# Attention window mask moved from the tensor engine to a vector add on PSUM scores, with a per-layer mask tile; reordered evacuation of the final output

A Trainium2 kernel in Tile, reviewed for correctness before it was run.

## The reference

~~~python
import jax, jax.numpy as jnp
from jax import lax
import numpy as np
D_MODEL = 2048
BATCH = 1
SEQ = 256
DEPTH = 2
CTX_LEN = 256
GRID_W = 64
CHUNK = 128
EPS = 1e-6
A_HEADS = 4
A_DIM = 128
A_WIDTH = A_HEADS * A_DIM
B_HEADS = 8
B_KV_HEADS = 2
HEAD_DIM = 128
B_GROUP = B_HEADS // B_KV_HEADS
B_WIDTH = B_HEADS * HEAD_DIM
B_KV_WIDTH = B_KV_HEADS * HEAD_DIM
WINDOW = 128
ROPE_THETA = 10000.0
ROPE_FREQS = HEAD_DIM // 4
C_GROUPS = 4
C_DIM = 128
C_WIDTH = C_GROUPS * C_DIM
MIX_WIDTH = A_WIDTH + B_WIDTH + C_WIDTH
SPLIT_SIZES = (A_WIDTH, A_WIDTH, A_WIDTH, B_WIDTH, B_KV_WIDTH, B_KV_WIDTH, B_WIDTH, C_WIDTH, C_WIDTH)
IN_COLS = 3 * A_WIDTH + 2 * B_WIDTH + 2 * B_KV_WIDTH + 2 * C_WIDTH
NEG_INF = -1e30
kernel_name = "hybrid_gmlp_swa_fnet_diffusion_trunk"
def rmsnorm(x, g):
    xf = x.astype(jnp.float32)
    y = xf * lax.rsqrt(jnp.mean(xf * xf, axis=-1, keepdims=True) + EPS)
    return (y * g.astype(jnp.float32)).astype(x.dtype)
def split_cols(proj):
    idx, acc = [], 0
    for s in SPLIT_SIZES[:-1]:
        acc += s
        idx.append(acc)
    return jnp.split(proj, idx, axis=-1)
def rope_tables(row, col):
    freqs = ROPE_THETA ** (-jnp.arange(ROPE_FREQS, dtype=jnp.float32) / ROPE_FREQS)
    ang = jnp.stack([row.astype(jnp.float32)[:, None] * freqs,
                     col.astype(jnp.float32)[:, None] * freqs], axis=1)
    ang = jnp.broadcast_to(ang[:, :, None, :], (ang.shape[0], 2, 2, ROPE_FREQS))
    ang = ang.reshape(ang.shape[0], HEAD_DIM)
    return jnp.cos(ang), jnp.sin(ang)
def rope_2d(x, cos, sin):
    shp = x.shape
    xf = x.astype(jnp.float32).reshape(*shp[:-1], 2, 2, ROPE_FREQS)
    rot = jnp.stack([-xf[..., 1, :], xf[..., 0, :]], axis=-2).reshape(shp)
    out = xf.reshape(shp) * cos[None, :, None, :] + rot * sin[None, :, None, :]
    return out.astype(x.dtype)
def chunk_gmlp(u, v, g_sgu, w_s, b_s):
    bsz, t, _ = v.shape
    nc = t // CHUNK
    vn = rmsnorm(v, g_sgu).reshape(bsz, nc, CHUNK, A_HEADS, A_DIM)
    mixed = jnp.einsum('hpq,bcqhd->bcphd', w_s, vn) + b_s.T[None, None, :, :, None]
    return u * mixed.reshape(bsz, t, A_WIDTH)
def fourier_mix(xc, w_f, b_f):
    bsz, t, _ = xc.shape
    xg = xc.reshape(bsz, t, C_GROUPS, C_DIM).astype(jnp.float32)
    y = jnp.fft.fft2(xg, axes=(1, 3), norm='ortho').real.astype(xc.dtype)
    y = jnp.einsum('btgc,gcd->btgd', y, w_f) + b_f
    return y.reshape(bsz, t, C_WIDTH)
def sink_column(sink, shape_prefix):
    s = sink.astype(jnp.float32).reshape(B_KV_HEADS, B_GROUP)
    return jnp.broadcast_to(s[:, :, None, None], shape_prefix + (1,))
def window_attention(q, k, v, k_ctx, v_ctx, sink):
    bsz, s, _, dh = q.shape
    nb = s // CHUNK
    scale = dh ** -0.5
    pad = ((0, 0), (CHUNK, CHUNK), (0, 0), (0, 0))
    kp = jnp.pad(k, pad).reshape(bsz, nb + 2, CHUNK, B_KV_HEADS, dh)
    vp = jnp.pad(v, pad).reshape(bsz, nb + 2, CHUNK, B_KV_HEADS, dh)
    kw = jnp.concatenate([kp[:, :-2], kp[:, 1:-1], kp[:, 2:]], axis=2)
    vw = jnp.concatenate([vp[:, :-2], vp[:, 1:-1], vp[:, 2:]], axis=2)
    qb = q.reshape(bsz, nb, CHUNK, B_KV_HEADS, B_GROUP, dh)
    s_loc = jnp.einsum('bnqkgd,bnjkd->bnkgqj', qb, kw).astype(jnp.float32) * scale
    s_ctx = jnp.einsum('bnqkgd,bmkd->bnkgqm', qb, k_ctx).astype(jnp.float32) * scale
    a = jnp.arange(CHUNK)[:, None]
    j = jnp.arange(3 * CHUNK)[None, :]
    blk = jnp.arange(nb)[:, None, None]
    key_pos = blk * CHUNK - CHUNK + j
    mask = (jnp.abs(j - CHUNK - a) <= WINDOW)[None] & (key_pos >= 0) & (key_pos < s)
    s_loc = jnp.where(mask[None, :, None, None], s_loc, NEG_INF)
    sk = sink_column(sink, (bsz, nb, B_KV_HEADS, B_GROUP, CHUNK))
    n_ctx = k_ctx.shape[1]
    p = jax.nn.softmax(jnp.concatenate([sk, s_ctx, s_loc], axis=-1), axis=-1)
    p_ctx = p[..., 1:1 + n_ctx].astype(v.dtype)
    p_loc = p[..., 1 + n_ctx:].astype(v.dtype)
    o = (jnp.einsum('bnkgqm,bmkd->bnqkgd', p_ctx, v_ctx)
         + jnp.einsum('bnkgqj,bnjkd->bnqkgd', p_loc, vw))
    return o.reshape(bsz, s, B_WIDTH)
def context_attention(q, k, v, sink):
    bsz, n, _, dh = q.shape
    qg = q.reshape(bsz, n, B_KV_HEADS, B_GROUP, dh)
    s = jnp.einsum('blkgd,bmkd->bkglm', qg, k).astype(jnp.float32) * (dh ** -0.5)
    sk = sink_column(sink, (bsz, B_KV_HEADS, B_GROUP, n))
    p = jax.nn.softmax(jnp.concatenate([sk, s], axis=-1), axis=-1)[..., 1:].astype(v.dtype)
    o = jnp.einsum('bkglm,bmkd->blkgd', p, v)
    return o.reshape(bsz, n, B_WIDTH)
def mixer_branches(proj, attn_fn, g_sgu, w_s, b_s, w_f, b_f):
    a_u, a_v, a_g, b_q, b_k, b_v, b_g, c_x, c_g = split_cols(proj)
    y_a = chunk_gmlp(jax.nn.gelu(a_u), jax.nn.gelu(a_v), g_sgu, w_s, b_s) * jax.nn.silu(a_g)
    y_b = attn_fn(b_q, b_k, b_v) * jax.nn.silu(b_g)
    y_c = fourier_mix(c_x, w_f, b_f) * jax.nn.silu(c_g)
    return jnp.concatenate([y_a, y_b, y_c], axis=-1)
def heads(t, n_heads):
    return t.reshape(t.shape[0], t.shape[1], n_heads, HEAD_DIM)
def setup_inputs(seed: int = 0) -> dict:
    key = jax.random.key(seed)
    ks = jax.random.split(key, 20)
    nrm = jax.random.normal
    f32 = jnp.float32
    return {
        "x": nrm(ks[0], (BATCH, SEQ, D_MODEL), f32),
        "c": nrm(ks[1], (BATCH, D_MODEL), f32),
        "ctx": nrm(ks[2], (BATCH, CTX_LEN, D_MODEL), f32),
        "c_ctx": nrm(ks[3], (D_MODEL,), f32),
        "w_mod": nrm(ks[4], (DEPTH, D_MODEL, 3 * D_MODEL), f32) * D_MODEL ** -0.5,
        "b_mod": nrm(ks[5], (DEPTH, 3 * D_MODEL), f32) * 0.01,
        "g_pre": 1.0 + 0.01 * nrm(ks[6], (DEPTH, D_MODEL), f32),
        "g_post": 1.0 + 0.01 * nrm(ks[7], (DEPTH, D_MODEL), f32),
        "w_in": nrm(ks[8], (DEPTH, D_MODEL, IN_COLS), f32) * D_MODEL ** -0.5,
        "w_out": nrm(ks[9], (DEPTH, MIX_WIDTH, D_MODEL), f32) * MIX_WIDTH ** -0.5,
        "g_sgu": 1.0 + 0.01 * nrm(ks[10], (DEPTH, A_WIDTH), f32),
        "w_sgu": nrm(ks[11], (DEPTH, A_HEADS, CHUNK, CHUNK), f32) * CHUNK ** -0.5,
        "b_sgu": nrm(ks[12], (DEPTH, A_HEADS, CHUNK), f32) * 0.01,
        "sink": nrm(ks[13], (DEPTH, B_HEADS), f32) * 0.5,
        "w_fourier": nrm(ks[14], (DEPTH, C_GROUPS, C_DIM, C_DIM), f32) * C_DIM ** -0.5,
        "b_fourier": nrm(ks[15], (DEPTH, C_GROUPS, C_DIM), f32) * 0.01,
    }
def reference(x, c, ctx, c_ctx, w_mod, b_mod, g_pre, g_post, w_in, w_out,
              g_sgu, w_sgu, b_sgu, sink, w_fourier, b_fourier):
    s = x.shape[1]
    rows = s // GRID_W
    row = jnp.repeat(jnp.arange(rows), GRID_W)
    col = jnp.tile(jnp.arange(GRID_W), rows)
    cos, sin = rope_tables(row, col)
    silu_c = jax.nn.silu(c)
    silu_cc = jax.nn.silu(c_ctx)
    for l in range(DEPTH):
        last = l == DEPTH - 1
        shift, scale, gate = jnp.split(silu_c @ w_mod[l] + b_mod[l], 3, axis=-1)
        shift_c, scale_c, gate_c = jnp.split(silu_cc @ w_mod[l] + b_mod[l], 3, axis=-1)
        h = rmsnorm(x, g_pre[l]) * (1.0 + scale[:, None]) + shift[:, None]
        h_c = rmsnorm(ctx, g_pre[l]) * (1.0 + scale_c) + shift_c
        proj = h @ w_in[l]
        proj_c = h_c @ w_in[l]
        pc = split_cols(proj_c)
        k_ctx = heads(pc[4], B_KV_HEADS)
        v_ctx = heads(pc[5], B_KV_HEADS)
        sink_l = sink[l]
        def latent_attn(bq, bk, bv):
            q = rope_2d(heads(bq, B_HEADS), cos, sin)
            k = rope_2d(heads(bk, B_KV_HEADS), cos, sin)
            return window_attention(q, k, heads(bv, B_KV_HEADS), k_ctx, v_ctx, sink_l)
        y = mixer_branches(proj, latent_attn, g_sgu[l], w_sgu[l], b_sgu[l],
                           w_fourier[l], b_fourier[l])
        y = rmsnorm(y @ w_out[l], g_post[l])
        x_new = x + gate[:, None] * y
        if not last:
            def ctx_attn(bq, bk, bv):
                return context_attention(heads(bq, B_HEADS), heads(bk, B_KV_HEADS),
                                         heads(bv, B_KV_HEADS), sink_l)
            y_c = mixer_branches(proj_c, ctx_attn, g_sgu[l], w_sgu[l], b_sgu[l],
                                 w_fourier[l], b_fourier[l])
            y_c = rmsnorm(y_c @ w_out[l], g_post[l])
            ctx = ctx + gate_c * y_c
        x = x_new
    return x
_drawn_inputs = setup_inputs
def setup_inputs(seed=0):
    import zlib
    import numpy as np
    out = dict(_drawn_inputs(seed))
    spreads = {}
    factors = {'b_mod': 3.051,
     'g_pre': 5.301,
     'g_post': 7.411,
     'g_sgu': 8.0,
     'b_sgu': 8.0,
     'sink': 8.0,
     'b_fourier': 8.0}
    for name, (base, spread) in spreads.items():
        noise = np.random.default_rng([zlib.crc32(name.encode()), seed]).standard_normal(out[name].shape)
        drawn = base * np.exp(spread * noise) if base else spread * noise
        out[name] = __import__('jax').numpy.asarray(drawn.astype(out[name].dtype))
    for name, factor in factors.items():
        out[name] = (out[name] * factor).astype(out[name].dtype)
    return out
~~~

## The kernel before

This version passed the check below.

Parts that the change does not touch are left out, as marked.

~~~python
from contextlib import ExitStack
import concourse.bass as bass
import concourse.tile as tile
from concourse import mybir
from concourse._compat import with_exitstack
F32 = mybir.dt.float32
F32R = mybir.dt.float32r
BF16 = mybir.dt.bfloat16
AF = mybir.ActivationFunctionType
ALU = mybir.AluOpType
P = 128
D = 2048
KT = D // P
S = 256
T = 2 * S
EPS = 1e-6
SCALE = 128 ** -0.5
NEG = -1e30
ORDER = [0, 1, 2, 3, 12, 13, 14, 15, 4, 5, 6, 7, 8, 9, 10, 11]
PAIRS, ALONE = [0], list(range(KT))
COL = dict(au=0, av=512, ag=1024, q=1536, k=2560, v=2816, bg=3072, cx=4096, cg=4608)
def units():
# ... lines 23 to 34 left out
UNITS = units()
UIDX = {}
for _i, _u in enumerate(UNITS):
    UIDX.setdefault(_u[0], []).append(_i)
CONST = [("ident", 128), ("sel", 2), ("selq", 32), ("cos", 256), ("sin", 256), ("cc", 128), ("sc", 128),
# ... lines 40 to 44 left out
NCONST = _o
NFIRST = 162
NKEEP = COFF["m0"][0]
VEC = [("bmod", 48), ("gpre", 16), ("gpost", 16), ("gsgu", 4), ("bf", 4)]
# ... lines 49 to 52 left out
NVEC = _o
@with_exitstack
def trunk_kernel(ctx: ExitStack, tc: tile.TileContext, xT, xhalf, cT, wss, wsl, wmod, win, wout0, wout1, const, vec, rows,
                 wmat, bs, sink, out):
    nc = tc.nc
    V, A, G, PE, DMA = nc.vector, nc.scalar, nc.gpsimd, nc.tensor, nc.sync
    pool = ctx.enter_context(tc.tile_pool(name="sb", bufs=1))
    psum = ctx.enter_context(tc.tile_pool(name="ps", bufs=1, space=bass.MemoryType.PSUM))
    W2K = 7
    cnt = [0]
    def sb(shape, dt, tag, bufs=1):
        cnt[0] += 1
        return pool.tile(shape, dt, tag=tag, bufs=bufs, name=f"{tag}_{cnt[0]}")
    def w2k(shape, dt=F32):
        return sb(shape, dt, "w2k", W2K)
    def mm_ps(name="mm"):
        cnt[0] += 1
        return psum.tile([P, 512], F32, tag="mm", bufs=6, name=f"ps_{name}_{cnt[0]}")
    def ms_ps(name="ms"):
        cnt[0] += 1
        return psum.tile([P, 512], F32, tag="ms", bufs=2, name=f"ps_{name}_{cnt[0]}")
# ... lines 74 to 228 left out
    LAG = 400
    YF = 4.0, 6.0
    YS = [4.0, 8.0], [8.5, 4.5]
    YM = [(13.0, 3.0), (3.0, 0.0)]
    RATE = dict(au0=2, cx0=2.2, ag0=2.2, cg0=2.2, k0=2, v0=2, q0=1.8, bg0=2.2, out0=2.8,
                k1=2.5, v1=2.5, q1=1, bg1=0.3, out1=1.4)
    NEAR = [0] * 14 + [1, 2, 3]
    LOADS = [1, 2, 0, 2, 1, 1, 1, 1, 1, 0, 2, 0, 1, 1, 1, 0]
    SPLITS = [1, 1, 0, 2, 0, 1, 1, 1, 1, 1, 0, 2, 0, 1, 1, 1]
    MIDDLE, EARLY = 3, 4
    LOWC = 60
    YT = 3.0
    GATES = {2: 0, 14: 1}, {7: 2}, {12: 3}, {}
    YG = 3.0
    YH = 2.0
    LATE = 12
    YX, YR, YB1 = [4.9, 2.2], 0.5, 1.2
    YC, YE = 1.5, 5.0
    YX1 = 12.0
    YQ, YA, YB = [5.5, 6.0], [10.0, 8.0], [3.8, 4.0]
# ... lines 249 to 274 left out
    HELD = 3
    NHI, NLO, NRAW = 4, 4, 3
    TAIL = [(("hl0 hl1", 1), ("hl2 hl3", 1)), (("hl4 hl5", 1), ("hl6 hl7", 1)),
            (("mraw", 2), ("mraw", 2)), (("macc", 1), ("ws bsb", 1)),
            (("yo8 yo9", 1), ("yo10 yo11", 1)), (("yo12 yo13", 1), ("yo14 yo15", 1))]
    TAILRAW = ["hl8 hl9", "hl10 hl11", "hl12 hl13", "hl14 hl15"]
    AU2 = [(("hh12 hl12", 1), ("hh13 hl13", 1)), (("yo4 yo5", 1), ("yo6 yo7", 1))]
    BACK = 8
    class Stream:
        AHEAD = 3
# ... lines 285 to 322 left out
        def emitting(self, cut=1024):
# ... lines 324 to 331 left out
            for i in range(0, 1024, cut):
# ... lines 333 to 339 left out
                yield
                with ExitStack() as after:
                    if n in self.under:
                        after.enter_context(tc.issue_after(self.under[n].ins))
# ... lines 344 to 356 left out
    W = Stream()
    def mm3(ps, st, mv, start, stop):
        PE.matmul(ps, st[0], mv[0], start=start, stop=False)
        PE.matmul(ps, st[0], mv[1], start=False, stop=False)
        PE.matmul(ps, st[1], mv[0], start=False, stop=stop)
    def part(w, c):
        def of(t):
            if not isinstance(t, list):
# ... lines 365 to 367 left out
        return of(w[0]), of(w[1])
    split = {}
    def split_into(hi, lo, src):
        A.copy(hi, src)
        V.tensor_tensor(out=lo, in0=src, in1=hi.bitcast(F32), op=ALU.subtract)
        return hi, lo
# ... lines 374 to 376 left out
    def rstd_cols(sums, n, dim):
        t = sb([P, 4], F32, "rs_a", 2)
        state["sum"] = V.tensor_scalar(out=t[:, :n], in0=sums, scalar1=1.0 / dim, scalar2=EPS, op0=ALU.mult,
                                       op1=ALU.add)
        r = sb([P, 4], F32, "rs_b", 2)
        state["pow"] = G.tensor_tensor(out=r[:, :n], in0=t[:, :n], in1=mhalf[:, :n], op=ALU.pow)
        return r
    def col_sums(ps, q, n, start=True, stop=True):
        if start:
            PE.matmul(ps[:, 0:n], ones, zero4[:, 0:n], start=True, stop=False)
        for j in range(n):
            PE.matmul(ps[:, j:j + 1], q[:, j * P:(j + 1) * P], ones[:, 0:1], start=False, stop=stop and j == n - 1)
    wz = sb([P, T], BF16, "join", 2)
    def warm(ps, n):
        for _ in range(n):
            PE.matmul(ps, wz[:, 0:P], wz, start=True, stop=True)
    def bcast(r, n):
        ps = ms_ps("rb")
        for j in range(n):
            PE.matmul(ps[:, j * P:(j + 1) * P], r[:, j:j + 1].to_broadcast([P, P]), ident, start=True, stop=True)
        return ps
    hh = [None] * KT
# ... lines 399 to 408 left out
    def make_h(l, k, rb, streams, between=()):
        if streams[0] == 0:
            new_h(k)
        t = w2k([P, T])
        for s in streams:
            sl = slice(s * S, (s + 1) * S)
            rsl = slice((s - streams[0]) * S, (s - streams[0] + 1) * S)
            V.scalar_tensor_tensor(out=t[:, sl], in0=yo[k][:, sl], scalar=gs[l][:, k, s:s + 1],
                                   in1=rb[:, rsl], op0=ALU.mult, op1=ALU.mult)
        for s in streams:
            sl = slice(s * S, (s + 1) * S)
# ... lines 420 to 427 left out
    def add_sq(acc, src, sl, first):
        if first:
            A.activation(acc[:, sl], src, AF.Square)
        else:
            q = w2k([P, T])
            A.activation(q[:, sl], src, AF.Square)
            V.tensor_tensor(out=acc[:, sl], in0=acc[:, sl], in1=q[:, sl], op=ALU.add)
    FULL, LAT, CTX = slice(0, T), slice(0, S), slice(S, T)
    PASS = 0.648 / T
    def tunit(n, sl=None, ps=None):
        sl = slice(0, n) if sl is None else sl
        ps = mm_ps("t") if ps is None else ps
        for k in range(KT):
            if k % 8 == 0:
                w = W.next()
            c = slice((k % 8) * P, (k % 8 + 1) * P)
            mm3(ps[:, sl], part(w, c), (hh[k][:, sl], hl[k][:, sl]), k == 0, k == KT - 1)
            later.tick(PASS * n)
        return ps
    def mm2(ps, w, h, k, low, stop=False):
        if low:
            PE.matmul(ps[:, 0:S], w[1], h[:, 0:S], start=False, stop=stop)
        else:
            PE.matmul(ps, w[0], h, start=k == 0, stop=stop)
    def joined(ps):
        t = sb([P, S], F32, "join", 2)
        A.copy(t, ps[:, S:T])
        V.tensor_tensor(out=t, in0=t, in1=ps[:, 0:S], op=ALU.add)
        return t
    def tunit1(streams):
        pss = [mm_ps("t") for _ in streams]
        for k0 in range(0, KT, 8):
            w = W.next()
            for low in ((1, 0) if k0 else (0, 1)):
                for k in range(k0, k0 + 8):
                    for s, ps in zip(streams, pss):
                        mm2(ps, part(w, slice((k - k0) * P, (k - k0 + 1) * P)), (hh, hl)[s][k], k, low,
                            k == KT - 1 and not low)
                        later.tick(PASS * S * (2 - low) / 3)
        return [joined(ps) for ps in pss]
    def hold_unit(ws, sl):
        ps = mm_ps("t")
        for k in range(KT):
            c = slice((k % 8) * P, (k % 8 + 1) * P)
            mm3(ps[:, sl], part(ws[k // 8], c), (hh[k][:, sl], hl[k][:, sl]), k == 0, k == KT - 1)
            later.tick(PASS * (sl.stop - sl.start))
        return ps
    blocks = [(k, 2) for k in range(0, 8, 2)] + [(k, 1) for k in range(8, KT)]
    def layer(l):
# ... lines 477 to 481 left out
        if last:
            a = sb([P, 4, 256], F32, "macc")
            c = [sb([P, 2, S], F32, f"kt{j}") for j in range(2)]
            for j in range(4):
                y1[j], y1[12 + j] = a[:, j], c[j // 2][:, j % 2]
        ytmp = (lambda k: y1.get(k)) if last else ysl
        av = [mm_ps("av") for _ in range(nt)]
        au = [mm_ps("au") for _ in range(2)] + [ms_ps("au") for _ in range(1 - l)]
        ws_ = {}
        def take(k, which=(0,)):
# ... lines 492 to 494 left out
        def start_av(k, ts):
            avw = ws_[0]
            c = slice((k % 2) * 512, (k % 2 + 1) * 512)
            for t in ts:
                sl = slice(t * P, (t + 1) * P)
                mm3(av[t], h_of(l, k, sl), part(avw, c), k == 0, k == KT - 1)
        def start_au(k, heads=(0, 1, 2)):
            for low, j in ((low, j) for low in range(2 if last else 1) for j in heads[:3 - l]):
                if j == 2:
                    c, auw = slice((k % 8) * P, (k % 8 + 1) * P), ws_[2]
                else:
                    c, auw = slice((k % 4) * 256 + j * P, (k % 4) * 256 + (j + 1) * P), ws_[1]
                if last:
                    mm2(au[j], part(auw, c), hh[k], k, low, k == KT - 1 and low == 1)
                else:
                    mm3(au[j], part(auw, c), (hh[k], hl[k]), k == 0, k == KT - 1)
            later.tick(PASS * 512 * nt + PASS * n * 2)
        if l == 0:
# ... lines 513 to 518 left out
            for k in range(KT):
# ... lines 520 to 572 left out
                else:
# ... lines 574 to 580 left out
                    else:
                        if k == KT - 2:
                            first_stage.close()
                        if k + 2 < KT:
                            banks["mod", k + 2] = banks["modc", k + 1] = ms_ps("mod")
                        splits()
                        mod_in(k + 2, 4)
                        if k + 1 < KT:
                            mod_in(k + 1)
                            make_h(0, k + 1, rb0, [0, 1])
                        mod_in(k + 2, 1)
                        start_av(k, range(nt // 2, nt))
                    if k >= KT - 2:
                        for _ in range(2):
                            with low(LAG), tc.issue_after(W.last.ins):
                                next(mods)
                    take(k, (1, 2))
                    start_au(k)
                    if k == EARLY:
                        mod_in(k + 2, 5)
        for i, (k0, nk) in enumerate(blocks if l else ()):
            for k in range(k0, k0 + nk):
                made = make_h(1, k, rbs[0], [0])
            if i == 0:
                w0 = len(W.out)
                W.behind = {w0: state["last"], w0 + 1: state["last"], w0 + 2: made}
                W.under = {w0: state["row"], w0 + 1: state["mean"], w0 + 2: made[1]}
                with tc.issue_after(made[0].ins), tc.issue_after(made[1].ins):
                    state["late"]()
            take(k0, (0, 1))
            start_av(k0, range(nt))
            if nk == 2:
                start_au(k0)
                start_av(k0 + 1, range(nt))
            start_au(k0 + nk - 1)
            if k0 == 8:
                border()
        if l == 0:
            for k in (0, 1, 2, 3, 12, 13, 14, 15):
                yo[k] = sb([P, T], F32, f"yo{k}")
            DMA.dma_start(cst[:, NFIRST - P:], const[:, NFIRST:NKEEP])
            with low(LOWC):
                raw = w2k([P, P])
                DMA.dma_start(raw, const[:, COFF["m0"][0]:COFF["ct"][0]])
                split["m0"] = sb([P, P], F32R, "m0r")
                A.copy(split["m0"], raw)
                tab = sb([P, 2, 2, P], F32, "nstrh")
                DMA.dma_start(tab, const[:, COFF["ct"][0]:NCONST].rearrange("p (i j t) -> p i j t", i=2, j=2))
        ws = sb([P, 4, P], F32, "ws")
        DMA.dma_start(ws, wmat[l, 0])
        wf = w2k([P, 4, P])
        DMA.dma_start(wf, wmat[l, 1])
        bsb = sb([P, 4, P], F32, "bsb")
        DMA.dma_start(bsb, bs[l][None].to_broadcast([P, 4, P]))
        skb = sb([P, 8], F32, "skb")
        DMA.dma_start(skb, sink[l][None].to_broadcast([P, 8]))
        nskb = sb([P, 8], F32, "nskb")
        V.tensor_scalar(out=nskb, in0=skb, scalar1=-1.0, scalar2=None, op0=ALU.mult)
        def branch_a():
            vt = [w2k([P, 512]) for _ in range(nt)]
            ss = sb([P, 4], F32, "ss")
            for j in range(len(au)):
                A.activation(ytmp(j), joined(au[j]) if last else au[j], AF.Gelu_apprx_tanh)
            for t in range(nt):
                A.activation(vt[t], av[t], AF.Gelu_apprx_tanh)
            for t in range(nt):
                state["gelu"] = A.activation(av[t], vt[t], AF.Square, accum_out=ss[:, t:t + 1])
            r = rstd_cols(ss[:, 0:nt], nt, 512)
            state["norm"] = state["pow"]
            for t in range(nt):
                V.tensor_scalar(out=vt[t], in0=vt[t], scalar1=r[:, t:t + 1], scalar2=None, op0=ALU.mult)
            yield 11.0 if l == 0 else 7.0
            for h in range(4):
                ps = ms_ps("mix")
                for t in range(nt):
                    PE.matmul(ps[:, t * P:(t + 1) * P], vt[t][:, h * P:(h + 1) * P], ws[:, h], start=True, stop=True)
                m = w2k([P, nt, P])
                V.scalar_tensor_tensor(out=m, in0=ps[:, 0:n].rearrange("p (t q) -> p t q", q=P),
                                       scalar=vc(l, "gsgu")[:, h:h + 1],
                                       in1=bsb[:, h].unsqueeze(1).to_broadcast([P, nt, P]),
                                       op0=ALU.mult, op1=ALU.add)
                V.tensor_tensor(out=ytmp(h), in0=ytmp(h), in1=m.rearrange("p t q -> p (t q)"), op=ALU.mult)
                yield (4.0 if h == 1 else 2.0) if l == 0 else (7.0 if h == 1 else 2.0)
        mg = sb([P, 4, 2, P], F32R, "mg"), sb([P, 4, 2, P], F32R, "mgl")
        def fourier_mats():
            for j, nm in enumerate(("cc", "sc")):
                ps = ms_ps("mg")
                PE.matmul(ps, cc(nm), wf.rearrange("p g d -> p (g d)"), start=True, stop=True)
                split_into(mg[0][:, :, j], mg[1][:, :, j], ps.rearrange("p (g d) -> p g d", d=P))
                yield YM[l][1]
            if not last:
                ps = ms_ps("dft")
                for j in range(2):
                    for i in range(2):
                        PE.transpose(ps[:, (2 * j + i) * P:(2 * j + i + 1) * P], tab[:, i, j], ident)
                split["dft"] = split_into(sb([P, T], F32R, "ctrh"), sb([P, T], F32R, "ctrl"), ps)
            yield 0.0
        def positions():
            cps = [mm_ps("cx") for _ in range(nt)]
            for k in range(KT):
                if k % 2 == 0:
                    w = W.next()
                for t in range(nt):
                    mm3(cps[t], h_of(l, k, slice(t * P, (t + 1) * P)),
                        part(w, slice((k % 2) * 512, (k % 2 + 1) * 512)), k == 0, k == KT - 1)
                later.tick(PASS * 512 * nt)
            if last:
                xh, xl = (sb([P, 2, 512], F32R, "mraw", 2) for _ in range(2))
                xs = [(xh[:, t], xl[:, t]) for t in range(2)]
            else:
                xs = [[sb([P, 512], F32R, f"yo{4 + 2 * t + i}") for i in range(2)] for t in range(4)]
            for x, ps in zip(xs, cps):
                split_into(*x, ps)
            return xs
        def fourier(g, xs):
            ns = n // S
            f1 = ms_ps("f1")
            for s in range(ns):
                for j in range(2):
                    mm3(f1[:, s * S:(s + 1) * S], part(xs[2 * s + j], slice(g * P, (g + 1) * P)),
                        part(split["dft"], slice(j * S, (j + 1) * S)), j == 0, j == 1)
            a = split_into(w2k([P, ns, S], F32R), w2k([P, ns, S], F32R),
                           f1[:, 0:n].rearrange("p (s t) -> p s t", t=S))
            yield YF[l]
            even, odd = (ps[:, 0:ns * w].rearrange("p (s t) -> p s t", t=w)
                         for ps, w in ((mm_ps("z"), P + 2), (mm_ps("f2"), P)))
            mm3(even, [m[:, g, 0] for m in mg], [t[:, :, 0:P + 2] for t in a], True, True)
            mm3(odd, [m[:, g, 1] for m in mg], [t[:, :, P:S] for t in a], True, True)
            e = w2k([P, ns, P + 2])
            A.activation(e, even, AF.Identity, bias=vc(l, "bf")[:, g:g + 1])
            y = ytmp(12 + g).rearrange("p (s t) -> p s t", t=S)
            A.copy(y[:, :, 0:P + 1:P], e[:, :, 0:P + 1:P])
            V.tensor_tensor(out=y[:, :, 1:P], in0=e[:, :, 1:P], in1=odd[:, :, 1:P], op=ALU.add)
            V.tensor_tensor(out=y[:, :, S - 1:P:-1], in0=e[:, :, 1:P], in1=odd[:, :, 1:P], op=ALU.subtract)
        def rope(hi, lo, ps, ctx=None):
            if ctx is None and hi.shape[-1] > S:
                ctx = ps[:, S:T]
            nrot[0] += 1
            rot = rots[nrot[0] % 4]
            for a in range(4):
                b = a ^ 1
                A.copy(rot[32 * a:32 * a + 32], ps[32 * b:32 * b + 32, 0:S])
            t = w2k([P, S])
            V.tensor_tensor(out=t, in0=ps[:, 0:S], in1=cc("cos"), op=ALU.mult)
            V.tensor_tensor(out=rot, in0=rot, in1=cc("sin"), op=ALU.mult)
            V.tensor_tensor(out=rot, in0=rot, in1=t, op=ALU.add)
            split_into(hi[:, LAT], lo[:, LAT], rot)
            if hi.shape[-1] > S:
                split_into(hi[:, CTX], lo[:, CTX], ctx)
        kt, vv = [], None
        rots, nrot = [], [0]
        def attention(h, ps):
            g = h // 4
            q = w2k([P, n], F32R), w2k([P, n], F32R)
            rope(*q, ps)
            yield YQ[l]
            sc, mx = [], sb([P, 4], F32, "mx", 2)
            for b in range(2):
                s = mm_ps("sc")
                mm3(s, part(q, slice(b * P, (b + 1) * P)), kt[g], True, False)
                mask = (identr, split["m0"]) if b == 0 else (split["m0"], identr)
                PE.matmul(s[:, (1 - b) * P:(2 - b) * P], *mask, start=False, stop=True)
                sc.append((s, T))
                V.tensor_reduce(out=mx[:, b:b + 1], in_=s, axis=mybir.AxisListType.X, op=ALU.max)
            if not last:
                s = mm_ps("scc")
                for b in range(2):
                    mm3(s[:, b * S:(b + 1) * S], part(q, slice(S + b * P, S + (b + 1) * P)),
                        part(kt[g], CTX), True, True)
                sc.append((s, S))
                V.tensor_reduce(out=mx[:, 2:4], in_=s.rearrange("p (b k) -> p b k", k=S),
                                axis=mybir.AxisListType.X, op=ALU.max)
            nm = sb([P, 4], F32, "nm", 2)
            V.tensor_scalar(out=nm[:, :nt], in0=mx[:, :nt], scalar1=-SCALE, scalar2=nskb[:, h:h + 1],
                            op0=ALU.mult, op1=ALU.min)
            es = sb([P, 4], F32, "es", 2)
            A.activation(es[:, :nt], nm[:, :nt], AF.Exp, bias=skb[:, h:h + 1])
            den = sb([P, 4], F32, "den", 2)
            prob = []
            for i, (s, w) in enumerate(sc):
                p = w2k([P, T])
                for b in range(T // w):
                    c = i + b
                    A.activation(p[:, b * w:(b + 1) * w], s[:, b * w:(b + 1) * w], AF.Exp, scale=SCALE,
                                 bias=nm[:, c:c + 1], accum_out=den[:, c:c + 1])
                prob.append(p)
            V.tensor_tensor(out=den[:, :nt], in0=den[:, :nt], in1=es[:, :nt], op=ALU.add)
            V.reciprocal(den[:, :nt], den[:, :nt])
            for i, (s, w) in enumerate(sc):
                for b in range(T // w):
                    c = i + b
                    A.activation(prob[i][:, b * w:(b + 1) * w], prob[i][:, b * w:(b + 1) * w], AF.Copy,
                                 scale=den[:, c:c + 1])
            yield YA[l]
            o, pts = None, []
            def pv(half):
                for j in range(2):
                    kk = 2 * half + j
                    dst, kv = (o[:, LAT], kk) if half < 2 else (o[:, CTX], 2 + j)
                    mm3(dst, part(vv, slice(kv * 256 + g * P, kv * 256 + (g + 1) * P)),
                        part(pts[half], slice(j * S, (j + 1) * S)), kk in (0, 4), kk in (3, 5))
            halves = 2 if last else 3
            for half in range(halves):
                tp = ms_ps("tp")
                for j in range(2):
                    for b in range(2):
                        kk = 2 * half + j
                        src = prob[b][:, kk * P:(kk + 1) * P] if half < 2 else \
                            prob[2][:, b * S + j * P:b * S + (j + 1) * P]
                        PE.transpose(tp[:, (2 * j + b) * P:(2 * j + b + 1) * P], src, ident)
                pts.append(split_into(w2k([P, 512], F32R), w2k([P, 512], F32R), tp))
                if half == 0:
                    o = mm_ps("o")
# ... lines 794 to 796 left out
            pv(halves - 1)
            A.copy(ysl(4 + h), o[:, 0:n])
        def gate(k, ps):
            assert not last or k < 4 or k in state["ctx"]
            th = w2k([P, n])
            A.activation(th, ps[:, 0:n], AF.Tanh, scale=0.5)
            V.scalar_tensor_tensor(out=th, in0=th, scalar=1.0, in1=ps[:, 0:n], op0=ALU.add, op1=ALU.mult)
            V.scalar_tensor_tensor(out=ysl(k), in0=th, scalar=0.5, in1=ysl(k) if 4 <= k < 12 else ytmp(k), op0=ALU.mult, op1=ALU.mult)
        later.add(branch_a())
        later.add(fourier_mats(), YM[l][0])
        later.tick(0.0)
        state["phase"] = f"au{l}"
        for h in range(len(au), 4):
            ps = tunit1([0])[0] if last else tunit(n, ps=ms_ps("t"))
            A.activation(ytmp(h), ps[:, 0:n], AF.Gelu_apprx_tanh)
        state["phase"] = f"cx{l}"
# ... lines 813 to 828 left out
        for j in range(2):
            pss = tunit1([0, 1]) if last else [tunit(T)]
            kt.append((sb([P, T], F32R, f"kt{j}"), sb([P, T], F32R, ("ws", "bsb")[j])))
            rope(*kt[j], *pss)
        state["phase"] = f"v{l}"
        vv = sb([P, 1024], F32R, "vv"), sb([P, 1024], F32R, "mg")
        vps = [mm_ps("v") for _ in range(4)]
        for k in range(KT):
# ... lines 837 to 839 left out
            for t in range(4):
                ts = slice(t * P, (t + 1) * P)
                mm3(vps[t][:, 0:256], h_of(l, k, ts), part(w, c), k == 0, k == KT - 1)
        for t in range(4):
            split_into(*part(vv, slice(t * 256, (t + 1) * 256)), vps[t][:, 0:256])
        if not last:
            for k in range(4, 12):
# ... lines 847 to 867 left out
    def o_evac(j, ps, o, acc, streams, first):
        for s in streams:
            sl = slice(s * S, (s + 1) * S)
            A.activation(o[:, sl], ps[:, sl], AF.Copy, scale=gg0[:, j, s:s + 1])
        sl = slice(streams[0] * S, (streams[-1] + 1) * S)
        add_sq(acc, ps[:, sl], sl, first)
    def out_proj():
# ... lines 875 to 883 left out
        for j in range(KT - HELD, KT):
            held.append([W.next(), W.next()])
            ps = hold_unit(held[-1], LAT)
            yo[j] = sb([P, T], F32, f"yo{j}")
            o_evac(j, ps, yo[j], acc, [0], False)
        later.add(boundary(acc), 1.0)
        for j in range(KT - HELD, KT):
            ps = hold_unit(held[j - KT + HELD], CTX)
            if j < KT - 1:
                with low(200):
                    o_evac(j, ps, yo[j], acc, [1], False)
        state["late"] = lambda: o_evac(KT - 1, ps, yo[KT - 1], acc, [1], False)
        W.stop = 0
        later.flush()
        return acc
    def finish():
        x1 = {}
        def turn():
            for j, tag in enumerate(("vv", "mg", "mgl", "kt0 kt1")):
                tag = tag.split()
                tl = [sb([P, 2 // len(tag), 512], F32, t) for t in tag]
                for t in range(2):
                    x1[j, t] = tl[0][:, t] if len(tl) == 1 else tl[t][:, 0]
                    ps = ms_ps("x1")
                    for i in range(4):
                        PE.transpose(ps[:, i * P:(i + 1) * P], yo[4 * j + i][:, t * P:(t + 1) * P], ident)
                    A.copy(x1[j, t], ps)
                    yield YT
        later.add(turn(), YT)
        state["phase"] = "out1"
        state["ones"] = sb([P, P], F32R, "join", 2)
        A.copy(state["ones"], ones)
        sums = sb([P, 2, 4], F32, "sums")
        gy = {}
        tot = sb([P, 2], F32, "tot")
        def products(c, k, t, ps):
            ts = slice(t * P, (t + 1) * P)
            mm3(ps, h_of(1, k, ts), part(w[k // 2], slice((k % 2) * 512, (k % 2 + 1) * 512)),
                k == 0, k == KT - 1)
        def evac(c, t, ps):
            gy[c, t] = sb([P, 512], F32, f"yo{2 * c + t}")
            A.activation(w2k([P, 512]), ps, AF.Square, accum_out=sums[:, t, c:c + 1])
            if c < 3:
                V.tensor_tensor(out=gy[c, t], in0=ps, in1=g1[c], op=ALU.mult)
            if c == 2:
                V.tensor_reduce(out=tot[:, t:t + 1], in_=sums[:, t, 0:3], axis=mybir.AxisListType.X, op=ALU.add)
                V.tensor_scalar(out=tot[:, t:t + 1], in0=tot[:, t:t + 1], scalar1=1.0 / D, scalar2=EPS,
                                op0=ALU.mult, op1=ALU.add)
        def close(t, ps):
            ms, r = (sb([P, 1], F32, t, 2) for t in ("rs_a", "rs_b"))
            V.tensor_scalar(out=ms, in0=sums[:, t, 3:4], scalar1=1.0 / D, scalar2=tot[:, t:t + 1], op0=ALU.mult,
                            op1=ALU.add)
            G.tensor_tensor(out=r, in0=ms, in1=mhalf[:, 0:1], op=ALU.pow)
            V.tensor_tensor(out=gy[3, t], in0=ps, in1=g1[3], op=ALU.mult)
            for c, i, n in ((0, 0, 256), (0, 256, 256), (1, 0, 512), (3, 0, 512), (2, 0, 512)):
                sl = slice(i, i + n)
                o = gy[c, t][:, sl]
                if c == 3:
                    A.activation(o, o, AF.Copy, scale=r)
                    G.tensor_tensor(out=o, in0=o, in1=x1[c, t], op=ALU.add)
                else:
                    V.scalar_tensor_tensor(out=o, in0=o, scalar=r, in1=x1[c, t][:, sl], op0=ALU.mult, op1=ALU.add)
                DMA.dma_start(out[t * P:(t + 1) * P, c * 512 + i:c * 512 + i + n], o)
        for c in range(4):
            pss = [mm_ps("y") for _ in range(2)]
            back = BACK if c == 3 else 0
            w = []
            for k in range(KT + back):
                if k < KT:
                    if k % 2 == 0:
                        w.append(W.next())
                    products(c, k, 0, pss[0])
                if k == KT - 1:
                    evac(c, 0, pss[0])
                    if c == 3:
                        close(0, pss[0])
                if k >= back:
                    products(c, k - back, 1, pss[1])
                later.tick(PASS * 1024)
                if k in GATES[c]:
                    later.add(gate1(GATES[c][k]))
            evac(c, 1, pss[1])
        close(1, pss[1])
    rbs = {}
    def rms_of(s, acc, wait):
        ps = ms_ps("rs")
        col_sums(ps, acc, 2)
        r = rstd_cols(ps[:, 0:2], 2, D)
        yield wait
        return bcast(r, 2)[:, 0:S]
    def boundary(acc):
        x0s = []
        def load():
            x0s.append(sb([P, 4, S], F32, "raw", NRAW))
            DMA.dma_start(x0s[-1], xhalf[0, len(x0s) - 1])
        for _ in range(2):
            load()
# ... lines 981 to 983 left out
        for k in range(KT):
            if k in (4, 8):
                load()
            V.tensor_tensor(out=yo[k][:, LAT], in0=yo[k][:, LAT], in1=r0, op=ALU.mult)
            (G if k % 2 else V).tensor_tensor(out=yo[k][:, LAT], in0=yo[k][:, LAT], in1=x0s[k // 4][:, k % 4],
                                              op=ALU.add)
            if k % 2 == 0:
                pair = w2k([P, 2, S])
            q = pair[:, k % 2]
            square = A.activation(q, yo[k][:, LAT], AF.Square)
            pend.append(q)
            if k % 8 == 7:
                yield YX[k // 8]
                for i, q in enumerate(pend):
                    kk = k + 1 - len(pend) + i
                    c = slice(32 * (kk % 4), 32 * (kk % 4) + 32)
                    PE.matmul(cs_ps[c, 0:S], ones[:, 0:32], q, start=kk < 4, stop=kk >= KT - 4,
                              tile_position=(0, 32 * (kk % 4)))
                pend = []
        row = w2k([P, S])
        state["last"], state["row"] = [square], V.tensor_copy(row, cs_ps[:, 0:S])
        yield YR
        ps = ms_ps("rs")
        for j in range(2):
            PE.matmul(ps[:, j:j + 1], row[:, j * P:(j + 1) * P], cc("sel")[:, 0:1], start=True, stop=True)
        r = rstd_cols(ps[:, 0:2], 2, D)
        state["mean"] = state["sum"]
# ... lines 1011 to 1015 left out
    def boundary_ctx(acc):
# ... lines 1017 to 1019 left out
        r0 = yield from rms_of(1, acc[:, CTX], 3.2)
        A.copy(r, r0)
        acc1 = acc[:, CTX]
        for k in range(KT + LATE):
            if k < KT:
                V.tensor_tensor(out=yo[k][:, CTX], in0=yo[k][:, CTX], in1=r, op=ALU.mult)
                if k < 8:
                    add(k)
                else:
                    with tc.issue_after(state["norm"].ins):
                        add(k)
            i = k - LATE
            if i >= 0:
                q = w2k([P, S]) if i else acc1
                with tc.issue_after(state["gelu"].ins):
                    A.activation(q, yo[i][:, CTX], AF.Square)
                if i:
# ... lines 1037 to 1048 left out
    LOWB = 100
    def lowered(gen):
        while True:
            with low(LOWB):
                d = next(gen, None)
            if d is None:
# ... lines 1055 to 1058 left out
    EN = mybir.EngineType
    first_stage = ExitStack()
    with tc.manual_schedule(engines={EN.PE}):
        first_stage.enter_context(tc.manual_schedule(engines={EN.DVE, EN.Activation, EN.SP}))
        DMA.dma_start(ct, cT)
        for k in range(KT):
            DMA.dma_start(yo[k], xT[k])
        raw = w2k([P, NFIRST])
        DMA.dma_start(raw, const[:, 0:NFIRST])
        DMA.dma_start(vecs, vec)
        V.memset(wz, 0.0)
        A.activation(cs, ct, AF.Silu)
        V.tensor_copy(cpad[:, :, 0:2], cs)
        sq, idle = mm_ps("rs2"), mm_ps("idle")
        for k in range(KT):
            q = w2k([P, T])
            A.activation(q, yo[k], AF.Square)
            if k % 4 == 0:
                warm(idle, 6)
            c = slice(32 * (k % 4), 32 * (k % 4) + 32)
            PE.matmul(sq[c], ones[:, 0:32], q, start=k < 4, stop=k >= KT - 4, tile_position=(0, 32 * (k % 4)))
        A.copy(identr, raw[:, 0:P])
        A.copy(cst[:, 0:NFIRST - P], raw[:, P:])
        row = w2k([P, T])
        A.copy(row, sq)
        m = mod_start(0, 1)
        next(m)
        W.load()
        next(m)
        warm(idle, 2)
        ps = ms_ps("rs")
        for j in range(4):
            PE.matmul(ps[:, j:j + 1], row[:, j * P:(j + 1) * P], cc("sel")[:, 0:1], start=True, stop=True)
        r0 = rstd_cols(ps[:, 0:4], 4, D)
        next(m)
# ... lines 1094 to 1096 left out
        rb0 = sb([P, T], F32, "acc")
        A.copy(rb0, rb)
        next(m)
        next(m)
# ... lines 1101 to 1111 left out
def _consts():
# ... lines 1113 to 1121 left out
    i, j = np.arange(P)[:, None], np.arange(P)[None, :]
    m0 = np.where(j <= i, 0.0, NEG)
    w = 2 * np.pi * ((i * j) % P) / P
    u = 2 * np.pi * ((t[:, None] * t[None, :]) % S) / S
# ... lines 1126 to 1129 left out
    selq = np.where(i % 32 == np.arange(32)[None, :], 1.0, 0.0)
    tab = dict(cos=cos, sin=sin, ident=np.eye(P), m0=m0, cc=np.cos(w), sc=np.sin(w), ct=ctm, nst=nst,
               sel=sel, selq=selq)
    return np.concatenate([tab[n].astype(f) for n, _ in CONST], 1)
def kernel(x, c, ctx, c_ctx, w_mod, b_mod, g_pre, g_post, w_in, w_out, g_sgu, w_sgu, b_sgu, sink,
# ... lines 1135 to 1140 left out
    A = np.ascontiguousarray
# ... lines 1142 to 1145 left out
    arrays = {
# ... lines 1147 to 1159 left out
        "wout1": A(w_out[1].reshape(KT, P, 4, 512)[ORDER]
                   .reshape(8, 2, P, 4, 512).transpose(3, 0, 2, 1, 4).reshape(4, 8, P, 1024)),
        "const": A(_consts()),
        "vec": A(np.concatenate([b_mod.reshape(2, 48, P), g_pre.reshape(2, 16, P), g_post.reshape(2, 16, P),
                                 g_sgu.reshape(2, 4, P), b_fourier], 1).transpose(2, 0, 1)),
# ... lines 1165 to 1168 left out
    }
    nc = _bacc.Bacc("TRN2", target_bir_lowering=False, num_devices=1)
    ins, args = {}, []
    for name, a in arrays.items():
        ins[f"in_{name}_dram"] = a
        args.append(nc.dram_tensor(f"in_{name}_dram", a.shape, _mybir.dt.from_np(a.dtype), kind="ExternalInput").ap())
    args.append(nc.dram_tensor("out_0_dram", (S, D), _mybir.dt.from_np(np.dtype("float32")),
                               kind="ExternalOutput").ap())
    with _tile.TileContext(nc) as tc:
        trunk_kernel(tc, *args)
    r = _run(nc, [ins], core_ids=[0])
# ... lines 1180 to 1182 left out
~~~

## The change

The window mask was added to the scores by an extra identity matmul per block. This version loads the mask once per layer, transposes it once on the tensor engine, and adds the right half of the pair to the scores with one vector add, taking two small matmuls per head off the busiest engine. The mask pair reuses an existing 2 KiB slot, so the dedicated rounded copy and its staging tile disappear. In the last projection, the four column groups all go through one fused multiply-add on the vector engine, and the final store is a short one.

~~~diff
--- before.py
+++ after.py
@@ -619,14 +619,13 @@
             for k in (0, 1, 2, 3, 12, 13, 14, 15):
                 yo[k] = sb([P, T], F32, f"yo{k}")
             DMA.dma_start(cst[:, NFIRST - P:], const[:, NFIRST:NKEEP])
             with low(LOWC):
-                raw = w2k([P, P])
-                DMA.dma_start(raw, const[:, COFF["m0"][0]:COFF["ct"][0]])
-                split["m0"] = sb([P, P], F32R, "m0r")
-                A.copy(split["m0"], raw)
                 tab = sb([P, 2, 2, P], F32, "nstrh")
                 DMA.dma_start(tab, const[:, COFF["ct"][0]:NCONST].rearrange("p (i j t) -> p i j t", i=2, j=2))
+        masks = sb([P, 2, P], F32, "acc")
+        with low(LOWC):
+            DMA.dma_start(masks[:, 0], const[:, COFF["m0"][0]:COFF["ct"][0]])
         ws = sb([P, 4, P], F32, "ws")
         DMA.dma_start(ws, wmat[l, 0])
         wf = w2k([P, 4, P])
         DMA.dma_start(wf, wmat[l, 1])
@@ -673,8 +672,11 @@
                 for j in range(2):
                     for i in range(2):
                         PE.transpose(ps[:, (2 * j + i) * P:(2 * j + i + 1) * P], tab[:, i, j], ident)
                 split["dft"] = split_into(sb([P, T], F32R, "ctrh"), sb([P, T], F32R, "ctrl"), ps)
+            ps = ms_ps("m0")
+            PE.transpose(ps[:, 0:P], masks[:, 0], ident)
+            A.copy(masks[:, 1], ps[:, 0:P])
             yield 0.0
         def positions():
             cps = [mm_ps("cx") for _ in range(nt)]
             for k in range(KT):
@@ -736,11 +738,11 @@
             yield YQ[l]
             sc, mx = [], sb([P, 4], F32, "mx", 2)
             for b in range(2):
                 s = mm_ps("sc")
-                mm3(s, part(q, slice(b * P, (b + 1) * P)), kt[g], True, False)
-                mask = (identr, split["m0"]) if b == 0 else (split["m0"], identr)
-                PE.matmul(s[:, (1 - b) * P:(2 - b) * P], *mask, start=False, stop=True)
+                mm3(s, part(q, slice(b * P, (b + 1) * P)), kt[g], True, True)
+                other = s[:, (1 - b) * P:(2 - b) * P]
+                V.tensor_tensor(out=other, in0=other, in1=masks[:, b], op=ALU.add)
                 sc.append((s, T))
                 V.tensor_reduce(out=mx[:, b:b + 1], in_=s, axis=mybir.AxisListType.X, op=ALU.max)
             if not last:
                 s = mm_ps("scc")
@@ -934,16 +936,12 @@
             V.tensor_scalar(out=ms, in0=sums[:, t, 3:4], scalar1=1.0 / D, scalar2=tot[:, t:t + 1], op0=ALU.mult,
                             op1=ALU.add)
             G.tensor_tensor(out=r, in0=ms, in1=mhalf[:, 0:1], op=ALU.pow)
             V.tensor_tensor(out=gy[3, t], in0=ps, in1=g1[3], op=ALU.mult)
-            for c, i, n in ((0, 0, 256), (0, 256, 256), (1, 0, 512), (3, 0, 512), (2, 0, 512)):
+            for c, i, n in ((0, 0, 256), (1, 0, 512), (2, 0, 512), (3, 0, 512), (0, 256, 256)):
                 sl = slice(i, i + n)
                 o = gy[c, t][:, sl]
-                if c == 3:
-                    A.activation(o, o, AF.Copy, scale=r)
-                    G.tensor_tensor(out=o, in0=o, in1=x1[c, t], op=ALU.add)
-                else:
-                    V.scalar_tensor_tensor(out=o, in0=o, scalar=r, in1=x1[c, t][:, sl], op0=ALU.mult, op1=ALU.add)
+                V.scalar_tensor_tensor(out=o, in0=o, scalar=r, in1=x1[c, t][:, sl], op0=ALU.mult, op1=ALU.add)
                 DMA.dma_start(out[t * P:(t + 1) * P, c * 512 + i:c * 512 + i + n], o)
         for c in range(4):
             pss = [mm_ps("y") for _ in range(2)]
             back = BACK if c == 3 else 0
~~~

## The check

The check is the build for the chip, then a run in the instruction-level simulator with its race detector on. The run must end, and the outputs must be finite and agree with the reference within bounds. The ways it can end:

A. it passes
B. a data race: two accesses to the same memory (SBUF, PSUM or DRAM) that nothing orders, a PSUM bank conflict among them
C. a semaphore race: a wait that different increments can meet, or an increment or clear that is not ordered with a wait and can change what the wait sees
D. deadlock or hang: instructions wait on each other for ever, whether the build finds the cycle, the simulator stops, or the run times out
E. NaN or inf turns up in an output or on the way
F. wrong values: finite, but they differ from the reference by more than the check allows
G. a read of memory that was never written or still holds another tile's data, or an access out of bounds
H. the build refuses the kernel: no space, an operand or instruction that the hardware rules do not allow, or a check of the builder such as low-precision accumulation
I. the chip stops the program with an error

## The review, before the run

**Mask values.** Before, `(identr, m0)` gave m0 on `s[:, P:2P]` for b = 0, and `(m0, identr)` gave m0ᵀ on `s[:, 0:P]` for b = 1. Now `masks[:, 0]` is m0 and `masks[:, 1]` is its transpose, added to the same columns. The signs and halves agree. A score plus -1e30 stays finite, and exp gives 0.

**Score bank.** `mm3(..., True, True)` writes all 512 columns and now ends the group. The vector add has one PSUM input and one SBUF input and a 4-byte output, which the Trainium skill's PSUM page allows. Tile orders it after the matmuls and before `tensor_reduce` and the exps. Safe.

**PSUM tag "ms".** `ms_ps("m0")` is one more short tile in a ring of two, freed by `A.copy`. A layer 0 `tunit` may hold the other bank, as it already could for "mg" and "dft". Safe.

**finish().** `gy[3, t]`, `r` and `x1[3, t]` are all written before the fused op. The five slices still cover 2048 columns once. Safe.

**Slot "acc", layer 0.** The tag has one buffer. `rb0` holds it, and its last reader, `make_h(0, k + 1, rb0, ...)`, is emitted before the mask DMA. The projection accumulator first writes after every layer 0 head is done. Safe.

**Slot "acc", layer 1.** This deserves the least trust. The accumulator returned by `out_proj` is almost certainly the tag's namesake, though its allocation is not shown. `boundary_ctx(acc)` keeps it alive: `rms_of(1, acc[:, CTX], 3.2)` reads it on PE. Then `acc1 = acc[:, CTX]` is reused as the running sum of squares (`q = w2k([P, S]) if i else acc1`). A closing PE sum over it very probably follows in the elided lines.

That generator appears to be started by `border()` at `k0 == 8`. It must still be running when layer 1's `branch_a` begins. Its adds for k ≥ 8 are issued after `state["norm"]` and its squares after `state["gelu"]`. These holds make sense only for the layer 1 instructions that `branch_a` creates. The first square comes at k = LATE = 12 of 28 trips, so the write to `acc1` and its closing sum are emitted after the new mask DMA.

The new tile cannot take the slot until every accessor of the old one has finished. Its DMA therefore waits for the accumulator's last use in the context boundary.

The reader of the mask is `PE.transpose(ps[:, 0:P], masks[:, 0], ident)` in `fourier_mats`. PE runs in written order under `tc.manual_schedule(engines={EN.PE})`. With `YM[1] = (3.0, 0.0)` the transpose is emitted about 3 µs of PE time after the layer 1 blocks end.

Rough clock from `border()`:
- Each later `start_au` ticks about 0.648·2 + 0.648 = 1.94, so seven blocks give 13.6, and the transpose lands near 16.6.
- The boundary loop starts near 5.8. It must reach k = 8 only after 13.6, then has 20 more trips before the closing sum.

The closing sum thus follows the transpose in PE order. The cycle is: transpose waits for the mask DMA, the DMA waits for the slot, the slot waits for the closing sum on PE, and the closing sum stands behind the transpose. The scheduler should find this at build time. It is not a stale read or a race, because Tile withholds the slot instead of sharing it.

It would be harmless if the projection accumulator had another tag, or if the accumulator's last use were emitted before the transpose. The shown yields and `issue_after` holds argue against the second.

**Other checks.** `masks` is 1 KiB in a 2 KiB slot, so space is no issue. Both halves are written before the layer 1 heads read them.

A 0.17, B 0.02, C 0.01, D 0.73, E 0.01, F 0.02, G 0.02, H 0.02, I 0.00
Forecast: D

## The result

The version deadlocked.

~~~text
DeadlockException: Deadlock detected!
Tile acc_1233_7122 (needed by I-7123, InstDMACopy from kernel.py::627) is waiting for a slot of tag 'acc' of pool 'sb' (bufs=1); all of that tag's slots are held by acc_933_5254.
Tile whi_1261_7220 (needed by I-7222, InstTensorCopy from kernel.py::339) is waiting for a slot of tag 'whi' of pool 'sb' (bufs=4); all of that tag's slots are held by whi_1219_7042, whi_1228_7088, whi_1250_7160, whi_1253_7182.
Tile raw_1276_7306 (needed by I-7307, InstDMACopy from kernel.py::321) is waiting for a slot of tag 'raw' of pool 'sb' (bufs=3); all of that tag's slots are held by raw_1260_7218, raw_1265_7246, raw_1273_7284.
If the tiles on a line above must be live at the same time, raise bufs= for their tag or give some of them another tag.
  line 1175, in kernel: with _tile.TileContext(nc) as tc:
~~~

## The repair

A later version passed the same check. Against the failing version:

~~~diff
--- before.py
+++ after.py
@@ -614,23 +614,22 @@
                 start_av(k0 + 1, range(nt))
             start_au(k0 + nk - 1)
             if k0 == 8:
                 border()
         if l == 0:
             for k in (0, 1, 2, 3, 12, 13, 14, 15):
                 yo[k] = sb([P, T], F32, f"yo{k}")
             DMA.dma_start(cst[:, NFIRST - P:], const[:, NFIRST:NKEEP])
             with low(LOWC):
+                split["m0"] = sb([P, P], F32, "m0r")
+                DMA.dma_start(split["m0"], const[:, COFF["m0"][0]:COFF["ct"][0]])
                 tab = sb([P, 2, 2, P], F32, "nstrh")
                 DMA.dma_start(tab, const[:, COFF["ct"][0]:NCONST].rearrange("p (i j t) -> p i j t", i=2, j=2))
-        masks = sb([P, 2, P], F32, "acc")
-        with low(LOWC):
-            DMA.dma_start(masks[:, 0], const[:, COFF["m0"][0]:COFF["ct"][0]])
         ws = sb([P, 4, P], F32, "ws")
         DMA.dma_start(ws, wmat[l, 0])
         wf = w2k([P, 4, P])
         DMA.dma_start(wf, wmat[l, 1])
         bsb = sb([P, 4, P], F32, "bsb")
         DMA.dma_start(bsb, bs[l][None].to_broadcast([P, 4, P]))
         skb = sb([P, 8], F32, "skb")
         DMA.dma_start(skb, sink[l][None].to_broadcast([P, 8]))
         nskb = sb([P, 8], F32, "nskb")
@@ -655,33 +654,35 @@
                     PE.matmul(ps[:, t * P:(t + 1) * P], vt[t][:, h * P:(h + 1) * P], ws[:, h], start=True, stop=True)
                 m = w2k([P, nt, P])
                 V.scalar_tensor_tensor(out=m, in0=ps[:, 0:n].rearrange("p (t q) -> p t q", q=P),
                                        scalar=vc(l, "gsgu")[:, h:h + 1],
                                        in1=bsb[:, h].unsqueeze(1).to_broadcast([P, nt, P]),
                                        op0=ALU.mult, op1=ALU.add)
                 V.tensor_tensor(out=ytmp(h), in0=ytmp(h), in1=m.rearrange("p t q -> p (t q)"), op=ALU.mult)
                 yield (4.0 if h == 1 else 2.0) if l == 0 else (7.0 if h == 1 else 2.0)
         mg = sb([P, 4, 2, P], F32R, "mg"), sb([P, 4, 2, P], F32R, "mgl")
+        masks = [split["m0"]]
         def fourier_mats():
             for j, nm in enumerate(("cc", "sc")):
                 ps = ms_ps("mg")
                 PE.matmul(ps, cc(nm), wf.rearrange("p g d -> p (g d)"), start=True, stop=True)
                 split_into(mg[0][:, :, j], mg[1][:, :, j], ps.rearrange("p (g d) -> p g d", d=P))
                 yield YM[l][1]
             if not last:
                 ps = ms_ps("dft")
                 for j in range(2):
                     for i in range(2):
                         PE.transpose(ps[:, (2 * j + i) * P:(2 * j + i + 1) * P], tab[:, i, j], ident)
                 split["dft"] = split_into(sb([P, T], F32R, "ctrh"), sb([P, T], F32R, "ctrl"), ps)
             ps = ms_ps("m0")
-            PE.transpose(ps[:, 0:P], masks[:, 0], ident)
-            A.copy(masks[:, 1], ps[:, 0:P])
+            PE.transpose(ps[:, 0:P], split["m0"], ident)
+            masks.append(sb([P, P], F32, "red" if last else "join", 2))
+            A.copy(masks[1], ps[:, 0:P])
             yield 0.0
         def positions():
             cps = [mm_ps("cx") for _ in range(nt)]
             for k in range(KT):
                 if k % 2 == 0:
                     w = W.next()
                 for t in range(nt):
                     mm3(cps[t], h_of(l, k, slice(t * P, (t + 1) * P)),
                         part(w, slice((k % 2) * 512, (k % 2 + 1) * 512)), k == 0, k == KT - 1)
@@ -735,19 +736,19 @@
             g = h // 4
             q = w2k([P, n], F32R), w2k([P, n], F32R)
             rope(*q, ps)
             yield YQ[l]
             sc, mx = [], sb([P, 4], F32, "mx", 2)
             for b in range(2):
                 s = mm_ps("sc")
                 mm3(s, part(q, slice(b * P, (b + 1) * P)), kt[g], True, True)
                 other = s[:, (1 - b) * P:(2 - b) * P]
-                V.tensor_tensor(out=other, in0=other, in1=masks[:, b], op=ALU.add)
+                V.tensor_tensor(out=other, in0=other, in1=masks[b], op=ALU.add)
                 sc.append((s, T))
                 V.tensor_reduce(out=mx[:, b:b + 1], in_=s, axis=mybir.AxisListType.X, op=ALU.max)
             if not last:
                 s = mm_ps("scc")
                 for b in range(2):
                     mm3(s[:, b * S:(b + 1) * S], part(q, slice(S + b * P, S + (b + 1) * P)),
                         part(kt[g], CTX), True, True)
                 sc.append((s, S))
                 V.tensor_reduce(out=mx[:, 2:4], in_=s.rearrange("p (b k) -> p b k", k=S),
~~~

## Which parts matter

Each of these was run through the same check:

- only the part of the repair at lines 744 to 744 (from `V.tensor_tensor(out=other, in0=other, in1=masks[:, b], op=ALU.add)`) of the failing version: was refused by the build ("AssertionError: tensor_tensor partition size mismatch: AP[0] has 128 partitions, AP[2] has 2 partitions /   line 445, in tunit: later.tick(PASS * n) /   line 270, in tick: self.step(t)")

## Why

**The lines at fault.** The change allocates `masks = sb([P, 2, P], F32, "acc")` in every layer and fills it with `DMA.dma_start(masks[:, 0], ...)`. Counting from the hunk header, that DMA is line 627 of the failing file, the line the tool names. The tag `acc` has one buffer.

**Code order.** The holder, `acc_933_5254`, comes first and the waiter, `acc_1233_7122`, later. The waiter cannot take the slot until every accessor of the holder has finished, including accessors emitted after line 627.

**Which tiles these are.** The message does not say which layer the waiter belongs to. The best reading is layer 1, with the layer 0 projection accumulator returned by `out_proj` as holder. The other two candidates have no readers late enough:
- `rb0` is last read, in the lines shown, by `make_h`, before the first mask tile.
- Layer 0's own mask tile is read only inside layer 0.

The accumulator lives on in `boundary_ctx(acc)`. That code reads `acc[:, CTX]`, then overwrites it through `q = w2k([P, S]) if i else acc1`. The write is held behind `state["gelu"]` and comes at the thirteenth of the `KT + LATE` = 28 trips.

**The cycle, as best supported.**
- `PE.transpose(ps[:, 0:P], masks[:, 0], ident)` needs the mask DMA.
- The DMA needs the `acc` slot.
- The slot needs the accumulator's last use, very probably a closing column sum on PE at the end of `boundary_ctx`.
- That sum stands behind the transpose, because `tc.manual_schedule(engines={EN.PE})` appears to keep PE in written order.

**The other two lines of the message** fit a stopped PE.
- All four `whi` slots are taken, two by tiles numbered after the mask tile. Their likely readers are matmuls queued on PE.
- `whi_1261_7220` therefore waits.
- All three `raw` slots then stay full, and the next load at line 321 waits.

These are consequences. Raising `bufs` for `whi` or `raw` would probably not break the cycle (not run).

**What the repair does.**
- It loads m0 once, in layer 0, into the dedicated `m0r` tile, and deletes the three lines that put a mask in `acc`. Nothing in the mask path then waits for the `acc` slot.
- The transposed copy moves to `"red" if last else "join"`.
- `masks = [split["m0"]]`, `masks.append(...)`, the transpose source and `masks[b]` follow from splitting one tile into two.

This removes the dependency itself, so it is a cure and not a silenced check.

**The run of a part.** Changing only line 744 to `masks[b]` was refused for a partition mismatch. `masks` was still one `[P, 2, P]` tile, so the index fell on dim 0. This shows only that the edit depends on the others. It says nothing about the deadlock.

**Unrelated lines.** The vector add of the mask, the `mm3(..., True, True)` and the reordered loop in `close` all remain in the version that passed.

**Not settled.** The accumulator's allocation and the end of `boundary_ctx` are left out, so the holder's identity and its final accessor are inferred. No run separates the new home of m0 from the new home of its transpose. Keeping the failing structure and only giving `masks` a tag of its own would remove this wait, if SBUF has the room (not run).

## On a chip

This program never reaches a chip, because the build stops when it finds the slot cycle. If the same waits were emitted as semaphores, PE would wait for ever on the mask DMA; the Trainium skill's "Debugging Trainium Hangs" lists an unsatisfiable set of dependencies or semaphore waits among the causes of kernel hangs. That a chip would hang here is an inference, not run.

## The review in hindsight

The review forecast D and named the tile, the slot and the cycle. The deciding step was to ask who still uses the single `acc` buffer in layer 1, instead of stopping at layer 0, where the reuse is harmless. It followed `acc1 = acc[:, CTX]` into `boundary_ctx`. It then saw from `state["norm"]` and `state["gelu"]` that the generator must still be running when layer 1's `branch_a` begins. From that it placed the accumulator's last use after the mask DMA in code order; its rough clock placed it after the transpose in PE order.

Three links were inferred: the accumulator's tag, the closing sum on PE and the start of `boundary_ctx` by `border()`. All lie in lines left out, and the review marked them as likely, not certain. Its clock (transpose near 16.6, loop start near 5.8) leans on yields that are partly out of sight, so those figures are rough. The holds alone put the last use after the mask DMA; that it also follows the transpose on PE rests on this clock, and the deadlock agrees with it.

It did not foresee the `whi` and `raw` lines of the message. These are probably the weight stream backing up behind PE and do not change the verdict.

## What to carry to other kernels

When a new tile borrows the tag of an existing single-buffer tile, list the old tile's last accessor on every loop trip, including accessors emitted later by deferred generators. If that accessor runs on an engine kept in written order, and an earlier instruction on the same engine needs the new tile, the build finds a deadlock. In a slot report with several lines, look first for the tile that the change introduced; full weight buffers on the other lines can be the back-up behind it.
